# A change to a kernel

A Trainium2 kernel in raw Bass. Each change is traced through the code before it is run; then its result is given, and at the end why.

## The inputs

From the reference program:

~~~python
D_MODEL = 1024
BATCH = 1
SEQ = 256
DEPTH = 1
CTX_LEN = 256
GRID_W = 64
N_HEADS = 8
HEAD_DIM = 64
D_ATTN = N_HEADS * 2 * HEAD_DIM
D_HYENA = D_MODEL
SHORT_CONV = 3
FILTER_EMB = 33
FILTER_ORDER = 64
DECAY_TARGET = 1e-2
FAST_DECAY_PCT = 0.3
SLOW_DECAY_PCT = 1.5
D_FF = 2816
ROPE_THETA = 10000.0
Q_BLOCK = 128
N_MOD = 9
N_PROJ = 3 * D_HYENA + 3 * D_ATTN + 2 * D_MODEL
SPLITS = (3 * D_HYENA, 3 * D_HYENA + D_ATTN, 3 * D_HYENA + 2 * D_ATTN, 3 * D_HYENA + 3 * D_ATTN)
EPS = 1e-6
RWKV_HEAD = 64
RWKV_HEADS = 8
RWKV_DIM = RWKV_HEADS * RWKV_HEAD
W_LORA = 64
A_LORA = 64
G_LORA = 128
DECAY_SCALE = math.exp(-0.5)
LNX_EPS = 64e-5
ATT_HEADS = 8
ATT_KV_HEADS = 2
ATT_HEAD = 64
ATT_DIM = ATT_HEADS * ATT_HEAD
KV_DIM = ATT_KV_HEADS * ATT_HEAD
WINDOW = 128
BLOCK = 128
NEG_INF = -1e30
N_EXPERTS = 16
CAPACITY_FACTOR = 2
EXPERT_FF = 1024
NORM_EPS = 1e-6
RWKV_COLS = 3 * RWKV_DIM + G_LORA + 2 * W_LORA + 2 * A_LORA
_drawn_inputs = setup_inputs
def setup_inputs(seed=0):
    out = dict(first_inputs(seed))
    for name, value in second_inputs(seed + 1).items():
        if name != "x":
            out[name + "_2"] = value
    return out
def setup_inputs(seed=0):
    import zlib
    import numpy as np
    out = dict(_drawn_inputs(seed))
    spreads = {}
    factors = {'norm_g': 3.218,
     'hy_conv_b': 47.46,
     'filt_b1': 5.152,
     'filt_b2': 4.894,
     'filt_b3': 3.166,
     'filt_freq': 8.0,
     'lambda_q1': 5.025,
     'lambda_k1': 7.134,
     'subln_g': 92.349,
     'w_up_f_2': 3.54,
     'w_up_b_2': 3.886,
     'k_k_2': 200.0,
     'ln_x_b_2': 7.825,
     'attn_sink_2': 14.864,
     'a_up_f_2': 2.703,
     'a_up_b_2': 2.935,
     'k_a_2': 3.783,
     'ln_x_w_2': 2.955}
    for name, (base, spread) in spreads.items():
        noise = np.random.default_rng([zlib.crc32(name.encode()), seed]).standard_normal(out[name].shape)
        drawn = base * np.exp(spread * noise) if base else spread * noise
        out[name] = jnp.asarray(drawn.astype(out[name].dtype))
    for name, factor in factors.items():
        out[name] = (out[name] * factor).astype(out[name].dtype)
    return out
~~~

## The kernel

This version passes the check below. Parts that the changes do not touch are left out, as marked.

~~~python
import math
import numpy as np
import concourse.bass as bass
from concourse import mybir
from contextlib import ExitStack
P = 128
D = 1024
T = 256
KD = D // P
D_FF = 2816
FT = D_FF // P
N_MOD = 9
HEADS = 8
N_EXP = 16
CAP = 2 * T // N_EXP
FFT = 2 * T
SLAB = 16 * P
# ... lines 18 to 21 left out
ADA_TURN = 4
IN_TURNS = 5
# ... lines 24 to 30 left out
EX_STEPS = 42
GROUP = 4
N_GROUPS = N_EXP // GROUP
# ... lines 34 to 50 left out
DENSE = [("ffn1_in", FT), ("ffn1_out", 22), ("z", 12), ("qk", 8), ("v", 4), ("gates", 8),
         ("hyout", 4), ("daout", 4), ("wo", 8), ("ffn2_in", FT), ("ffn2_out", 22), ("rwkv", 18.5 + 12)]
# ... lines 53 to 55 left out
for _name, _count in DENSE:
    SLAB0[_name] = _at
    _at += _count
# ... lines 59 to 65 stand in the diff
          ("ffn2_in", {0: 1, 1: 1, 2: 1, 3: 1, 5: 1, 6: 1}), ("ffn2_seven", {0: 10, 1: 10, 2: 9, 3: 9}), ("ffn2_out", _rot(16)),
          ("shift", {0: 4, 1: 3, 2: 3, 3: 3, 5: 1, 6: 1}), ("kkn", {5: 1, 6: 1}), ("lora", {7: 3, 5: 3, 6: 2}),
          ("aq", {b: 1 for b in (7, 5, 6, 0, 1, 2)}), ("toks", {5: 3, 6: 3})]
# ... lines 69 to 72 left out
STAGES += [("gn", {0: 1, 1: 1, 2: 1, 3: 1, 5: 2, 6: 2}), ("batt", {0: 4, 1: 4, 5: 4, 6: 4, 7: 4}),
           ("gates2", _rot(12, (2, 3))), ("proja", _rot(8)), ("projr", _rot(8)), ("wout", _rot(16)),
           ("route", {7: 1, 0: 1, 1: 1, 2: 1}), ("htok", {5: 2, 6: 2}), ("gather0", {5: 1, 6: 1}),
           ("moe", {0: 2 * N_GROUPS, 1: 2 * N_GROUPS, 2: 2 * N_GROUPS, 3: 2 * N_GROUPS,
                     5: 3 * N_GROUPS - 1, 6: 3 * N_GROUPS - 1, 7: N_GROUPS})]
# ... lines 78 to 87 left out
    i, q_ = at
    return a * q_ + b if i is None else i * (4 * a) + (a * (2 + q_) + b)
def set_count(at, a, b=0):
    i, q_ = at
    return a * (q_ // 2) + b if i is None else i * (2 * a) + (a * (1 + q_ // 2) + b)
EARLY = (0, 1, 2, 3, 5, 6)
EARLY_PAIRS = len(EARLY) // 2
# ... lines 95 to 108 left out
def constants():
# ... lines 110 to 118 left out
    out["decay"] = decay.reshape(2, P, D).transpose(1, 0, 2).reshape(P, 2 * D).copy()
    tt = np.arange(T)[:, None].astype(np.float64)
    ff = np.arange(T)[None, :].astype(np.float64)
    re = np.cos(2 * np.pi * tt * ff / FFT)
    im = -np.sin(2 * np.pi * tt * ff / FFT)
    last = (-1.0) ** np.arange(T)
    fu = np.concatenate([re, im], axis=1)
    fu[:, T] = last
    out["Fu"] = fu.reshape(2, P, 2 * T).transpose(1, 0, 2).reshape(P, 4 * T).astype(f32)
    alt = re[:, :P].copy()
    alt[:, 0] = last
    out["Falt"] = alt.reshape(2, P, P).transpose(1, 0, 2).reshape(P, 2 * P).astype(f32)
    inv = np.concatenate([2 * re.T, 2 * im.T], axis=0) / FFT
    inv[0] = 1.0 / FFT
    inv[T] = last / FFT
    out["Finv"] = inv.reshape(4, P, T).transpose(1, 0, 2).reshape(P, 4 * T).astype(f32)
    p = np.arange(P)
    pos = np.arange(T)
# ... lines 137 to 146 stand in the diff
    headbc = np.zeros((HEADS, HEADS, P), f32)
    for j in range(HEADS):
        headsel[:, j, j] = 1.0
        headbc[j, j, :] = 1.0
    adasel = np.zeros((P, 4), f32)
    for half in range(2):
        for par in range(2):
# ... lines 154 to 160 stand in the diff
    lev = []
    for flip in (False, True):
        for lv in range(N_LEV):
# ... lines 164 to 166 left out
            lev.append(np.concatenate([full[:H, :H], full[H:, H:]], axis=0))
    q = np.arange(2)[None, :, None] * P + p[:, None, None]
    rel = np.abs(np.arange(T)[None, None, :] - q).astype(np.float64)
    dist = np.where(rel <= 128, -rel, -1e33)
# ... lines 171 to 177 stand in the diff
    return w.reshape(k // P, P, n // P, P).transpose(2, 0, 1, 3)
def slabs(b):
    b = b.reshape(-1, P, P)
    pad = -len(b) % 16
    if pad:
        b = np.concatenate([b, np.zeros((pad, P, P), b.dtype)])
    return b.reshape(-1, 16, P, P).transpose(0, 2, 1, 3).reshape(-1, P, SLAB)
def wide(w, n=256):
    return w.reshape(KD, P, -1, n).transpose(2, 1, 0, 3).reshape(-1, P, KD * n)
def k_pairs(w):
    return w.reshape(KD // 2, 2, P, D).transpose(0, 2, 1, 3).reshape(KD // 2, P, SLAB)
def cols(v):
    return v.reshape(-1, P).T
def pad_rows(v):
    return np.concatenate([v, np.zeros((P - v.shape[0], v.shape[1]), v.dtype)], axis=0)
def lay_out(inp):
# ... lines 194 to 205 left out
    qcols = np.concatenate([np.arange(1920 + 64 * h, 1920 + 64 * h + 64) for h in order])
    arows = np.concatenate([np.arange(64 * h, 64 * h + 64) for h in order])
    bq = blocks(w2[:, qcols])
    second = np.concatenate([
        *(b2[i:i + 1].reshape(-1, P, P) for i in RW_TILES), bq.reshape(-1, P, P), b2[19:37].reshape(-1, P, P),
        blocks(g["w_proj_attn_2"][0][arows]).reshape(-1, P, P), blocks(g["w_proj_rwkv_2"][0]).reshape(-1, P, P),
        *(blocks(g["w_out_2"][0]).reshape(-1, P, P) for _ in range(2))])
    dense = np.concatenate([
        slabs(f1), *(slabs(blocks(g["w_ff_out"][0, 0])) for _ in range(2)), slabs(blocks(w_in[:, :5 * D])),
        wide(w_in[:, 5 * D:6 * D]), slabs(blocks(w_in[:, 6 * D:])), slabs(blocks(g["w_hy_out"][0])),
        slabs(blocks(g["w_da_out"][0])), *(slabs(blocks(g["w_o"][0])) for _ in range(2)),
        slabs(ffn_in(g["w_ff_in"][0, 1])), *(slabs(blocks(g["w_ff_out"][0, 1])) for _ in range(2)), slabs(second)])
    assert dense.shape == (N_DENSE, P, SLAB), dense.shape
    gate, up, down = (np.stack([k_pairs(w) for w in g[n][0]]).reshape(N_GROUPS, GROUP, KD // 2, P, SLAB).swapaxes(1, 2)
                      for n in ("exp_w_gate_2", "exp_w_up_2", "exp_w_down_2"))
# ... lines 221 to 228 stand in the diff
    tokens = np.concatenate([xT, cT], axis=2).transpose(1, 0, 2).reshape(P, KD * 2 * T)
    cond = np.stack([cols(g["c"][0]), cols(g["c_ctx"])], axis=2).reshape(P, KD * 2)
    cond_wide = np.broadcast_to(np.concatenate([g["c"][0], g["c_ctx"]])[None, :], (P, 2 * D))
    def mu(v):
        return v.reshape(15, P)[RW_TILES].T
    cw = g["hy_conv_w"][0]
    parts = {
        "b_ada": cols(g["b_ada"][0]), "g": cols(g["norm_g"][0]), "cw0": cols(cw[0]), "cw1": cols(cw[1]),
        "cw2": cols(cw[2]), "cb": cols(g["hy_conv_b"][0]), "hyb": cols(g["hy_bias"][0]), "subg": cols(g["subln_g"][0]),
        "fb": np.tile(np.stack([g["filt_b1"][0], g["filt_b2"][0], g["filt_b3"][0]], axis=1), (2, 1)),
        "ffreq": np.tile(g["filt_freq"][0][:, None], (2, 1)),
        "lam": pad_rows(np.stack([g["lambda_q1"][0], g["lambda_q2"][0], g["lambda_k1"][0], g["lambda_k2"][0]], axis=1)),
        "nmix": cols(g["norm_mix_g_2"][0]), "mup": mu(g["mu_prev_2"][0]), "mun": mu(g["mu_next_2"][0]),
        "w0": np.concatenate([cols(g["w0_f_2"][0]), cols(g["w0_b_2"][0])], axis=1),
        "a0": np.concatenate([cols(g["a0_f_2"][0]), cols(g["a0_b_2"][0])], axis=1),
        "kk": cols(g["k_k_2"][0]), "ka": cols(g["k_a_2"][0]), "rk": cols(g["r_k_2"][0].reshape(-1)),
# ... lines 245 to 262 left out
def build(nc, dram, out_dram):
# ... lines 264 to 267 left out
    mult, add, sub, mx_op, mn_op = ALU.mult, ALU.add, ALU.subtract, ALU.max, ALU.min
    ds = bass.ds
    ctx = ExitStack()
    with ctx:
        def sb(name, shape):
            return ctx.enter_context(nc.sbuf_tensor(name, shape, fp32))
        def sem(name):
            return ctx.enter_context(nc.semaphore(name))
        PAGE = 2048
        N_PAGES = 23
        arena = sb("arena", [P, N_PAGES * PAGE])
        def page(at, words, a=None):
            lo = int(at * PAGE)
# ... lines 281 to 290 left out
        ex_step = [page(i, GROUP * SLAB) for i in (19, 15, 0, 11)]
        ex_flat = [page(i, SLAB) for i in EX_PAGES]
        col_sb = sb("col_sb", [P, N_COLS])
        small = sb("small", [P, N_SMALL])
# ... lines 295 to 300 left out
        ex_late = [[page(5, D), page(5.5, D)], [page(6, D), page(6.5, D)], [page(4.5, D), sil[:, :]],
                   [page(8, D), page(8.5, D)], [page(10.5, D), sq[:, :]]]
# ... lines 303 to 311 left out
        def c(name, j=0, n=1):
            return col_sb[:, COL0[name] + j:COL0[name] + j + n]
# ... lines 314 to 323 stand in the diff
        cond_v = cond_s[:, :].rearrange("p (k r) -> p k r", r=32)
        sil_v = sil[:, :].rearrange("p (s n) -> p s n", n=512)
# ... lines 326 to 334 left out
        hid1 = page(8, FT * 512, 512)
# ... lines 336 to 352 left out
        rope = page(19.5, 512, 256)
# ... lines 354 to 385 left out
        US = page(8, 15 * 256, 256)
# ... lines 387 to 441 left out
        OHT = rstd[:, T:2 * T]
# ... lines 443 to 445 left out
        hidT = page(5.5, 1024, P)
        ys4 = page(8.5, 1024)
# ... lines 448 to 453 left out
        raw_v = raw[:, :].rearrange("p (s n) -> p s n", n=256)
        ps = [ctx.enter_context(nc.psum_tensor(f"bank{i}", [P, 512], fp32)) for i in range(8)]
        slab_loaded = [sem(f"slab_loaded{i}") for i in range(RING)]
        slab_started = sem("slab_started")
        ex_loaded = [sem(f"ex_loaded{i}") for i in range(EX_RING)]
        ex_late_in = [sem(f"ex_late_in{i}") for i in range(EX_LATE)]
        ex_next_in = [sem(f"ex_next_in{i}") for i in range(3)]
        ex_step_in = [sem(f"ex_step_in{i}") for i in range(4)]
        ex_last_in = sem("ex_last_in")
        ex_started = sem("ex_started")
        full = [sem(f"full{i}") for i in range(8)]
        evac = [sem(f"evac{i}") for i in range(8)]
        head_in = [sem(f"head_in{j}") for j in range(KD)]
        consts_in = sem("consts_in")
# ... lines 468 to 524 left out
        y_ready = sem("y_ready")
        nm_ready = sem("nm_ready")
        p_ready = sem("p_ready")
# ... lines 528 to 534 stand in the diff
        kksq_ready = sem("kksq_ready")
        ss_ready = sem("ss_ready")
        nrm_ready = sem("nrm_ready")
# ... lines 538 to 573 left out
        def take(pe, stage, b, k):
            v = FILLS[stage][b] + k
            if not (isinstance(v, int) and v == 0):
                pe.wait_ge(evac[b], v)
        def got(eng, stage, b, k):
            eng.wait_ge(full[b], FILLS[stage][b] + k + 1)
        def evacuated(eng, stage, b, k):
            eng.wait_ge(evac[b], FILLS[stage][b] + k + 1)
# ... lines 582 to 584 left out
            def do(self, ins):
                self.n += 1
                ins.then_inc(self.s, 1)
            def settle(self):
                self.eng.wait_ge(self.s, self.n)
        class Stream:
# ... lines 591 to 593 left out
            def block(self):
                first = self.at == 0
                if first:
                    s = self.slab % self.n
                    self.eng.wait_ge(self.loaded[s], 16 * (self.slab // self.n + 1) + self.turn)
# ... lines 599 to 603 left out
            def whole(self, slots):
                assert self.at == 0
                s = self.slab % self.n
                self.eng.wait_ge(self.loaded[s], 16 * (self.slab // self.n + 1) + self.turn)
# ... lines 608 to 615 left out
        def scatter_fills(i, last):
            k = i * 3 + (1 if last else 2)
            return (2, i * 2 + 1), (3, i * 2 + 1), (5, k), (6, k)
        @block.sync
        def _(sp):
            sp.dma_start(cond[:, :], dram["cond"]).then_inc(cols_in, 16)
            sp.dma_start(col_sb[:, :], dram["cols"]).then_inc(cols_in, 16)
            sp.dma_start(small[:, :], dram["small"]).then_inc(consts_in, 16)
# ... lines 624 to 636 left out
            def expert(*slots):
                for s in slots:
                    sp.dma_start(ex_flat[s], dram["experts"][s]).then_inc(ex_loaded[s], 16)
            def expert_late(n):
                for par in range(2):
                    sp.dma_start(ex_late[n][par], dram["experts"][EX_RING + n][:, par * D:par * D + D]).then_inc(ex_late_in[n], 16)
# ... lines 643 to 678 left out
            for n in range(3):
                sp.wait_ge(ex_started, 2 * GROUP)
                sp.dma_start(ex_next[n], dram["experts"][EX_RING + EX_LATE + n]).then_inc(ex_next_in[n], 16)
            def step(j, weights, used):
                sp.wait_ge(ex_started, used)
                sp.dma_start(ex_step[j], weights).then_inc(ex_step_in[j], 16)
            for j, used in enumerate((3, 4, 5, 7)):
                step(j, dram["experts_ring"][j], GROUP * used)
            rounds = (EX_STEPS - 1) // 4 - 1
            with sp.Fori(1, 1 + rounds) as i:
                for j in range(4):
                    step(j, dram["experts_ring"][ds(i * 4 + j, 1), :, :].rearrange("s p n -> (s p) n"),
# ... lines 691 to 700 stand in the diff
            sp.wait_ge(out_stored, 64)
        @block.gpsimd
        def _(pool):
# ... lines 704 to 708 left out
            for n, op in enumerate((add, sub)):
                nc.gpsimd.tensor_tensor(w4_parts[n], w4[:, 0:D], w4[:, D:2 * D], op).then_inc(w4_ready, 1)
# ... lines 711 to 781 left out
        def _(pe):
# ... lines 783 to 794 left out
            def stat(r, j, n):
                ready, used, at = sums(r)
                pe.wait_ge(ready, KD * at + j + 1)
                if j == 0:
                    pe.wait_ge(evac[4], norm_fill(r))
                mm(ps[4][:, 0:n], lhsT=ones, rhs=square_slot(r, j, n), start=j == 0, stop=j == 7)\
                    .then_inc(used if j < 7 else full[4], 1)
            def stat_of_sum(r, n):
# ... lines 803 to 805 left out
                mm(ps[4][:, 0:n], lhsT=ones, rhs=sum_slot(r, n), start=True, stop=True).then_inc(full[4], 1)
# ... lines 807 to 813 left out
            def ada_sums(stage, k, kp):
                if kp == 0:
                    take(pe, stage, 7, k)
                pe.wait_ge(head_in[4 * k + kp], 16)
                slab = head_flat[4 * k + kp]
# ... lines 819 to 851 left out
            mm(ps[5][:, 0:2], lhsT=ones[0:64, :], rhs=tiny[0:64, 0:2], start=True, stop=True).then_inc(full[5], 1)
# ... lines 853 to 864 left out
            def filter_spectrum(tiles_):
                for n in tiles_:
# ... lines 867 to 870 left out
                    for kt in range(2):
                        lhs = Falt[:, kt, :] if part == 4 else Fu[:, kt, part * P:part * P + P]
# ... lines 873 to 898 left out
            def in_plain(at, started=True):
                slot = st.slab % RING
                w, a = ring[slot], SETS[at[1] % 2][0]
                pe.wait_ge(slab_loaded[slot], 16 * (st.slab // RING + 1) + st.turn)
# ... lines 903 to 929 left out
            def ffn1_in():
# ... lines 931 to 938 left out
                pe.wait_ge(in_hid, FT)
# ... lines 940 to 945 left out
            def seven(at):
# ... lines 947 to 949 left out
                pe.wait_ge(slab_loaded[slot], 16 * (st.slab // RING + 1) + st.turn)
# ... lines 951 to 987 left out
            ffn1_in()
            for t in range(2 * KD):
                take(pe, "ffn1_out", t % 4, t // 4)
                product(ps[t % 4][:, 0:T], FT, lambda k: x_then_ctx(t, k), full[t % 4])
# ... lines 992 to 1003 stand in the diff
                take(pe, "ut", 5 + half, n // 2)
                for q_ in range(4):
# ... lines 1006 to 1008 left out
            def values(stage, s):
                slot = st.slab % RING
                pe.wait_ge(slab_loaded[slot], 16 * (st.slab // RING + 1))
# ... lines 1012 to 1019 left out
                st.slab += 1
# ... lines 1021 to 1049 left out
            def hyena_out(ks):
                for k in ks:
                    w, first = st.block()
                    ins = mm(ps[4][:, 0:T], lhsT=w, rhs=hy[:, k, :], start=k == 0, stop=k == KD - 1)
# ... lines 1054 to 1060 stand in the diff
            for hd in range(HEADS):
                if hd + 1 < HEADS:
                    scores(hd + 1)
# ... lines 1064 to 1379 left out
            for i in range(2):
                take(pe, "gn", i, 0)
                mm(ps[i][:, :], lhsT=blk, rhs=page(5.5 + 0.25 * i, 512), start=True, stop=True).then_inc(full[i], 1)
# ... lines 1383 to 1481 left out
            def gather(stage, k, i, lo=0, hi=KD):
                for f in range(lo, hi):
                    half, q_ = divmod(f, 4)
                    if q_ == 0:
                        take(pe, stage, 5 + half, k)
                    for tt in range(2):
                        ins = mm(ps[5 + half][:, q_ * P:q_ * P + P], lhsT=htok[:, tt, f * P:f * P + P],
                                 rhs=OH[:, tt, ds(i * P, P)], start=tt == 0, stop=tt == 1)
                    if q_ == 3:
                        ins.then_inc(full[5 + half], 1)
# ... lines 1492 to 1494 left out
            gather("gather0", 0, 0, 0, 6)
            def expert_slab(n):
                if n < EX_RING:
                    pe.wait_ge(ex_loaded[n], 16)
                    return ex_flat[n][:, 0:D], ex_flat[n][:, D:2 * D]
                if n < EX_RING + EX_LATE:
                    pe.wait_ge(ex_late_in[n - EX_RING], 32)
                    return ex_late[n - EX_RING]
# ... lines 1503 to 1525 stand in the diff
                                     rhs=slab[e][par][:, half * 512:half * 512 + 512],
                                     start=kp == 0 and par == 0, stop=kp == KD // 2 - 1 and par == 1)
                            if par == half == e == 0:
                                ins.then_inc(ex_started, GROUP)
                        if kp == KD // 2 - 1 and par == 1:
                            ins.then_inc(full[banks[half]], 1)
            def group(i, last=False, first=False):
                take(pe, "moe", 2, i * 2)
                take(pe, "moe", 3, i * 2)
                for kp in range(KD // 2):
                    if kp == 2:
                        if first:
                            gather("gather0", 0, 0, 6, KD)
                        pe.wait_ge(evac[6], FILLS["moe"][6] + i * 3)
                    if kp > 0:
                        group_product((0, 1), kp, xg, i, 2 * kp)
                    group_product((2, 3), kp, xg, i, 2 * kp + 1)
                pe.wait_ge(group_choice, i + 1)
                take(pe, "moe", 7, i)
# ... lines 1545 to 1547 left out
                for half in range(2):
                    evacuated(pe, "moe", 2 + half, i * 2)
                    take(pe, "moe", 5 + half, i * 3)
                    for q_ in range(4):
# ... lines 1552 to 1575 stand in the diff
                group_product((0, 1), 0, xg, i, 0)
            evacuated(pe, "gather0", 5, 0)
            gate_start(0)
            group(0, first=True)
            with pe.Fori(1, N_GROUPS - 1) as i:
                evacuated(pe, "moe", 5, i * 3 - 2)
                gate_start(i)
                group(i)
# ... lines 1584 to 1591 stand in the diff
            act.dma_start(filt, dram["filt"]).then_inc(filters_in, 16)
            act.dma_start(zT, dram["zT"]).then_inc(filters_in, 16)
            act.dma_start(w4, dram["w4"]).then_inc(w4_in, 16)
# ... lines 1595 to 1605 left out
            def root(r, n):
                act.wait_ge(full[4], norm_fill(r) + 1)
                A(sd[:, 0:n], ps[4][:, 0:n], ACT.Sqrt, bias=eps[:, 0:1], scale=1.0 / D).then_inc(evac[4], 1)
# ... lines 1609 to 1622 left out
            def filter_spectrum(tiles_):
                for n in tiles_:
                    half, part = n // 5, n % 5
                    got(act, "kdft", n % 4, n // 4)
                    A(Kspec[:, part, half * 512:half * 512 + 512], ps[n % 4][:, :], ACT.Copy,
                      scale=nobwd0 if part == 2 else 1.0).then_inc(evac[n % 4], 1)
# ... lines 1629 to 1635 left out
            act.dma_start(page(19.5, 512), dram["rope"]).then_inc(spectra_in, 16)
# ... lines 1637 to 1661 left out
            def ada_load(t, i, turn=0):
                at = i * ADA_TURN + (t + ADA_RING + turn * ADA_TURN)
                act.wait_ge(ada_used, i * (ADA_TURN + 1) + (t + 2 + turn * (ADA_TURN + 1)))
# ... lines 1665 to 1697 left out
            for t in range(1, 3):
                leave("ffn1_out", 3, y1, t, T)
            root(2, T)
            for t in range(3, KD):
                leave("ffn1_out", 3, y1, t, T)
# ... lines 1703 to 1713 left out
                    square(4, n - 4, X[:, n - 4, T:2 * T], T)
                elif n == 13:
                    root(4, T)
# ... lines 1717 to 1723 stand in the diff
            for n in range(16):
                s, tt = n // 4, n % 4
                got(act, *(("v", tt, s) if s < 3 else ("v_end", tt, 0)))
# ... lines 1727 to 1735 left out
            def exps(hd, banks):
                act.wait_ge(nm_ready, hd + 1)
                o = 4 * (hd % 2)
                for b in banks:
# ... lines 1740 to 1848 left out
            for k in range(3):
# ... lines 1850 to 1853 left out
                for b in (5, 6):
                    got(act, "toks", b, k)
                    dst = Vtok[:, b - 5, :] if k == 0 else toks[:, 2 * (k - 1) + b - 5, :]
                    A(dst, ps[b][:, :], ACT.Copy).then_inc(evac[b], 1)
# ... lines 1858 to 1863 left out
            for s in range(2):
# ... lines 1865 to 1873 left out
                for d in range(2):
                    if s:
                        got(act, "tail0", 2 + d, 0)
                    for par in range(1 + s):
                        b = 2 + 4 * d + par
                        got(act, f"wv{s}", b, 0)
                        if s:
                            dst, src = Wsb[d].rearrange("p (j r) n -> p j r n", r=2)[:, :, par, :], ps[b][:, 0:256].rearrange("p (j n) -> p j n", n=64)
                        else:
                            dst, src = Wsb[d], ps[b][:, :].rearrange("p (h n) -> p h n", n=64)
                        A(dst, src, ACT.Copy).then_inc(evac[b], 1)
# ... lines 1885 to 1941 left out
            for lo, hi in ((2, KD), (KD, 2 * KD)):
                A(gates2[:, lo:hi, :], gates2[:, lo:hi, :], ACT.Sigmoid).then_inc(gates_ready, 1)
# ... lines 1944 to 1948 left out
            for half in range(2):
# ... lines 1950 to 1957 left out
                A(sd[:, half:half + 1], ps[4][:, 0:1], ACT.Sqrt, bias=eps[:, 0:1], scale=1.0 / D).then_inc(evac[4], 1)
# ... lines 1959 to 1966 left out
            def group(i, last=False):
# ... lines 1968 to 1974 left out
                A(hidT[:, 0:4, :], ps[5][:, :].rearrange("p (k n) -> p k n", n=P), ACT.Copy).then_inc(evac[5], 1)
                got(act, "moe", 0, i * 2 + 1)
                A(ys4[:, 0:512], ps[0][:, :], ACT.Copy).then_inc(evac[0], 1)
# ... lines 1978 to 1990 left out
        def _(dve):
            V = nc.vector
# ... lines 1993 to 2012 left out
            def normalise_steps(src, dst, parts):
                scaled = []
                def step(j):
# ... lines 2016 to 2025 left out
            def normalise(src, dst, parts):
# ... lines 2027 to 2033 left out
                step = normalise_steps(src, dst, parts)
                for j in range(KD + 1):
                    step(j)
            def residual_steps(y, lo, n, gn_, src, dst):
                scaled = []
                def step(j):
# ... lines 2040 to 2042 left out
                    if j:
                        dve.wait_ge(dve_step, scaled[j - 1])
                        tt_(dst[:, j - 1, lo:lo + n], src[:, j - 1, lo:lo + n], y[:, j - 1, lo:lo + n], add).then_inc(x_ready, 1)
                return step
            def residual(stage, y, lo, n, gn_, src, dst):
# ... lines 2048 to 2050 left out
                step = residual_steps(y, lo, n, gn_, src, dst)
                for j in range(KD + 1):
                    step(j)
            def weight_sums(at, slab):
                s, slot = at[1] % 2, slab % RING
                w = ring[slot]
                turn = 0 if at[0] is None else at[0] * 16
                dve.wait_ge(slab_loaded[slot], turn + 16 * (slab // RING + 1))
# ... lines 2059 to 2087 left out
            V.tensor_copy(tiny[:, 2:4], ps[5][:, 0:2]).then_inc(evac[5], 1)
# ... lines 2089 to 2094 left out
            def ada_sums(stage, k):
                got(dve, stage, 7, k)
                V.tensor_copy(ada_rows[:, :], ps[7][:, :]).then_inc(evac[7], 1)
# ... lines 2098 to 2113 left out
            V.memset(ada_acc[:, :], 0.0).then_inc(ada_used, 1)
# ... lines 2115 to 2133 left out
            def ada_tile(t, i, turn=0, scratch=sq):
                w = ada_ring[t]
                dve.wait_ge(ada_in[t], i * 16 + 16 * (turn + 1))
                dve.wait_ge(ada_used, i * (ADA_TURN + 1) + (t + 1 + turn * (ADA_TURN + 1)))
                stt(scratch[:, :], w, 1.0, cond_wide[:, 0:D], mult, mult, accum_out=ada_acc[:, 2 * t:2 * t + 1])
                stt(w, w, 1.0, cond_wide[:, D:2 * D], mult, mult, accum_out=ada_acc[:, 2 * t + 1:2 * t + 2]).then_inc(ada_used, 1)
            def ada_bias(i, turn=0):
                first, n = i * ADA_TURN + (turn * ADA_TURN + N_HEAD_MODS * KD), ADA_TURN
                dve.wait_ge(ada_used, i * (ADA_TURN + 1) + (ADA_TURN + 1) * (turn + 1))
# ... lines 2143 to 2196 left out
            def seven_sums(at):
                s, slab = at[1] % 2, SLAB0["ffn2_in"] + EARLY_PAIRS + at[1]
                w = ring[slab % RING]
                dve.wait_ge(slab_loaded[slab % RING], at[0] * 16 + 16 * (slab // RING + 1))
# ... lines 2201 to 2251 left out
            V.reciprocal(tiny[:, 8:16], tiny[:, 8:16]).then_inc(kn_ready, 1)
# ... lines 2253 to 2260 left out
            def ada_late(n):
                turn = IN_TURNS + n // ADA_TURN
# ... lines 2263 to 2285 left out
            for n in range(24):
                b, dst = n % 4, (x0, u, zv)[n // 8][:, n % 8, :]
                dve.wait_ge(z_scaled, n + 1)
                do(stt(dst[:, 1:T], ps[b][:, 0:T - 1], c("cw0", n), dst[:, 1:T], mult, add))
                settle()
                stt(dst[:, 0:T - 1], ps[b][:, 1:T], c("cw2", n), dst[:, 0:T - 1], mult, add).then_inc(evac[b], 1)
                if n >= 16:
                    evacuated(dve, "z", b, n // 4)
                    tt_(u[:, n - 16, :], u[:, n - 16, :], dst, mult).then_inc(hyena_ready, 1)
                if n == 0:
                    inverse_root(3, T)
                    for b_ in range(4):
                        evacuated(dve, "ffn1_out", b_, 3)
# ... lines 2299 to 2301 left out
                    settle()
                if 1 <= n <= KD + 1:
# ... lines 2304 to 2322 stand in the diff
                V.tensor_copy(utok[:, kt, half * 512:half * 512 + 512], ps[5 + half][:, :]).then_inc(evac[5 + half], 1)
            for i in range(4):
                j, half = i // 2, i % 2
                o = slice(half * 512, half * 512 + 512)
# ... lines 2327 to 2383 left out
            V.reciprocal(fh[0:HEADS, 0:T], fh[0:HEADS, T:2 * T]).then_inc(hr_ready, 1)
# ... lines 2385 to 2447 left out
            def shifted(t):
                b, dst = shift_at(t)[0], US[:, t, :]
# ... lines 2450 to 2452 left out
                stt(dst[:, 0:T - 1], ps[b][:, 1:T], c("mun", t), dst[:, 0:T - 1], mult, add).then_inc(evac[b], 1)
# ... lines 2454 to 2459 left out
            def kk_sums():
# ... lines 2461 to 2465 left out
                V.tensor_copy(tiny[:, 0:1], nrm[:, 0:1]).then_inc(ss_ready, 1)
# ... lines 2467 to 2529 left out
            for s in range(2):
                for d in range(2):
                    for hd in range(HEADS):
# ... lines 2533 to 2535 left out
                        V.copy_predicated(AM[:, 8 * d + hd, :], keep_bits[:, d, :], ps[b][:, :]).then_inc(evac[b], 1)
# ... lines 2537 to 2548 left out
                for lv in range(1, N_LEV):
                    for d in range(2):
# ... lines 2551 to 2556 left out
                        for dst, b, k in ((Xw[:, 8 * d:8 * d + 8, :], bx, lv), (XT[:, 8 * d:8 * d + 8, :], bt, lv - 1)):
                            got(dve, f"inv{s}", b, k)
                            tt_(dst, dst, ps[b][:, :].rearrange("p (i n) -> p i n", n=H), sub).then_inc(evac[b], 1)
                got(dve, f"tail{s}", 3, 0)
                ts_(nU[1], ps[3][:, :].rearrange("p (h n) -> p h n", n=64), -1.0, None, mult).then_inc(evac[3], 1)
                for d in range(2):
# ... lines 2563 to 2566 left out
                    if s == 0:
                        b = 5 * d + 1
                        V.tensor_copy(w_c, y_ps).then_inc(evac[5 * d], 1)
# ... lines 2570 to 2676 left out
            for i in range(CAP // 8):
                do(V.max(top, work if i else affT))
                settle()
                if i + 1 < CAP // 8:
                    V.match_replace(work, top, work if i else affT, -1.0).then_inc(topk_round, 1)
# ... lines 2682 to 2701 left out
            V.tensor_copy(xg[:, 4:8, :], ps[6][:, :].rearrange("p (k n) -> p k n", n=P)).then_inc(evac[6], 1)
            dve.wait_ge(oh_ready, 3)
            evacuated(dve, "route", 2, 0)
            def group(i, last=False):
                for tt in range(2):
                    ins = tt_(OHW_g[:, tt, :].rearrange("p (e r) -> p e r", r=CAP), per_expert[tt][:, ds(i * GROUP, GROUP), :],
                              aff[:, tt, ds(i * GROUP, GROUP)].unsqueeze(2).to_broadcast([P, GROUP, CAP]), mult)
                ins.then_inc(group_choice, 1)
                for half in range(2):
                    o = slice(half * 512, half * 512 + 512)
                    evacuated(dve, "moe", half, i * 2)
                    got(dve, "moe", 2 + half, i * 2)
                    tt_(hid[:, o], msil[:, o], ps[2 + half][:, :], mult).then_inc(evac[2 + half], 1)
                got(dve, "moe", 7, i)
# ... lines 2716 to 2727 stand in the diff
            with dve.Fori(0, N_GROUPS - 1) as i:
                group(i)
            group(N_GROUPS - 1, last=True)
# ... lines 2731 to 2748 left out
~~~

## The check

Each version is built for the chip and then run in the instruction-level simulator with its race detector on. The run must end, and the outputs must be finite and agree with the reference within bounds. A version can fail by a data race, a semaphore race, a deadlock, NaN or inf, wrong values, a read of memory that it has not written, or a refusal by the build. The simulator fills memory that was never written with NaN and refuses most reads of bytes that still belong to an earlier tile.

## Change 1, to the kernel above

~~~diff
--- before.py
+++ after.py
@@ -59,7 +59,7 @@
 def _rot(n, banks=(0, 1, 2, 3)):
     return {b: len(range(i, n, len(banks))) for i, b in enumerate(banks)}
 STAGES = [("mlp", {5: 3}), ("lam", {5: 1}), ("ada_head", {7: 2, 6: 2}), ("w4", _rot(8)), ("kdft", _rot(10)),
-          ("norm0", {4: 1}), ("ffn1_in", {b: FT // 2 for b in range(8)}), ("ffn1_out", _rot(16)), ("z", _rot(24)), ("qk", _rot(16)), ("ut", {5: 2, 6: 2}), ("v", _rot(12)),
+          ("norm0", {4: 1}), ("ffn1_in", {b: FT // 2 for b in range(8)}), ("ffn1_out", _rot(16)), ("z", _rot(24)), ("qk", {**_rot(16), 5: 8, 6: 8}), ("ut", {5: 2, 6: 2}), ("v", _rot(12)),
           ("uspec", {0: 2, 1: 2, 2: 2, 3: 2}), ("v_end", _rot(4)), ("yinv", _rot(8)), ("gates", _rot(16)),
           ("att", {0: 8, 1: 8, 2: 8, 3: 8, 5: 8, 6: 8, 7: 8}), ("onorm", {5: 1, 0: 1, 1: 1, 2: 1, 3: 1}),
           ("daout", _rot(8)), ("wo", _rot(16)),
@@ -137,10 +137,15 @@
     invf = (f32(10000.0) ** (-np.arange(0, 32, 2, dtype=f32) / f32(32))).astype(f32)
     rc = np.where(((p % 64) // 32 == 0)[:, None], (pos // 64)[None, :], (pos % 64)[None, :]).astype(f32)
     ang = (rc * invf[p % 16][:, None]).astype(f32)
-    turn = np.where(p % 32 < 16, -1.0, 1.0).astype(f32)[:, None]
-    out["rope"] = np.concatenate([np.cos(ang), turn * np.sin(ang)], axis=1).astype(f32)
+    out["rope"] = np.concatenate([np.cos(ang), np.sin(ang)], axis=1).astype(f32)
     eye = np.eye(P, dtype=f32)
     blk = (p[:, None] // 64 == p[None, :] // 64).astype(f32)
+    perm = np.zeros((P, P), f32)
+    for m in range(P):
+        if m % 32 < 16:
+            perm[m + 16, m] = -1.0
+        else:
+            perm[m - 16, m] = 1.0
     nobwd0 = np.ones((P, 1), f32)
     nobwd0[0] = 0.0
     headsel = np.zeros((P, HEADS, HEADS), f32)
@@ -154,7 +159,7 @@
             for r in range(2):
                 adasel[32 * (2 * half + par) + r, 2 * half + r] = 1.0
     iota = np.broadcast_to(np.arange(1, CAP + 1, dtype=f32), (P, CAP))
-    out["small"] = np.concatenate([eye, np.ones((P, P), f32), blk, nobwd0, headsel.reshape(P, 64), iota, adasel], axis=1)
+    out["small"] = np.concatenate([eye, np.ones((P, P), f32), blk, perm, nobwd0, headsel.reshape(P, 64), iota, adasel], axis=1)
     out["headbc"] = headbc.reshape(HEADS, HEADS * P)
     s, u = p[:, None], p[None, :]
     keep = [np.concatenate([a, b, a, b], axis=1) for a, b in (((s < u), (s <= u)), ((s > u), (s >= u)))]
@@ -171,7 +176,7 @@
     eye2 = np.concatenate([np.eye(H), np.eye(H)], axis=0)
     out["masks"] = np.concatenate([*keep, *lev, eye2, dist.reshape(P, 2 * T)], axis=1).astype(f32)
     return out
-N_SMALL = 3 * P + 1 + 64 + CAP + 4
+N_SMALL = 4 * P + 1 + 64 + CAP + 4
 N_MASKS = 2 * 4 * P + 2 * N_LEV * H + H + 2 * T
 def blocks(w):
     k, n = w.shape
@@ -221,8 +226,9 @@
     gate_up = np.stack([gate, up], axis=2).reshape(N_GROUPS, -1, P, SLAB)
     experts = np.concatenate([gate_up, down.reshape(N_GROUPS, -1, P, SLAB)], axis=1).reshape(-1, P, SLAB)
     experts_ring = experts[EX_SINGLE:].reshape(EX_STEPS, GROUP, P, 2, D).transpose(0, 2, 1, 3, 4).copy()
-    experts_ring[-1] = experts_ring[-1].reshape(P, GROUP, 2, D).transpose(0, 2, 1, 3).reshape(P, GROUP, 2, D)
     experts_ring = experts_ring.reshape(EX_STEPS, P, GROUP * SLAB)
+    last_down = experts[-4 * GROUP:].reshape(2, 2, GROUP, P, 2, 2, D // 2)
+    experts_ring[-4:] = last_down.transpose(5, 0, 3, 1, 4, 2, 6).reshape(4, P, GROUP * SLAB)
     experts = experts[:EX_SINGLE]
     xT = g["x"][0].T.reshape(KD, P, T)
     cT = g["ctx"][0].T.reshape(KD, P, T)
@@ -314,10 +320,11 @@
         ident = small[:, 0:P]
         ones = small[:, P:2 * P]
         blk = small[:, 2 * P:3 * P]
-        nobwd0 = small[:, 3 * P:3 * P + 1]
-        headsel = small[:, 3 * P + 1:3 * P + 65].rearrange("p (h m) -> p h m", m=HEADS)
+        perm = small[:, 3 * P:4 * P]
+        nobwd0 = small[:, 4 * P:4 * P + 1]
+        headsel = small[:, 4 * P + 1:4 * P + 65].rearrange("p (h m) -> p h m", m=HEADS)
         headbc = page(19, HEADS * P, P)[0:HEADS]
-        iota = small[:, 3 * P + 65:N_SMALL - 4]
+        iota = small[:, 4 * P + 65:N_SMALL - 4]
         adasel = small[:, N_SMALL - 4:N_SMALL]
         ada_rows = sd
         mods_v = mods[:, :].rearrange("p (m j r) -> p m j r", m=N_MOD, r=2)
@@ -528,7 +535,6 @@
         osq_ready = sem("osq_ready")
         hr_ready = sem("hr_ready")
         mix_ready = sem("mix_ready")
-        turned = sem("turned")
         us_scaled = sem("us_scaled")
         act_us = sem("act_us")
         kkr_ready = sem("kkr_ready")
@@ -691,10 +697,10 @@
                          i * (4 * GROUP) + GROUP * (4 + j))
             step(0, dram["experts_ring"][EX_STEPS - 2], GROUP * (EX_STEPS + 2))
             sp.wait_ge(ex_started, GROUP * (EX_STEPS + 3))
-            for par in range(2):
-                o = slice(par * GROUP * D, par * GROUP * D + GROUP * D)
+            for n, (lo, hi) in enumerate(((0, 2), (2, 3), (3, 4))):
+                o = slice(lo * SLAB, hi * SLAB)
                 sp.dma_start(ex_step[1][:, o], dram["experts_ring"][EX_STEPS - 1][:, o])\
-                    .then_inc(ex_last_in if par else ex_step_in[1], 16)
+                    .then_inc(ex_last_in if n else ex_step_in[1], 16)
             for q_ in range(4):
                 sp.wait_ge(out_ready, q_ + 1)
                 sp.dma_start(out_dram[:, 512 * q_:512 * q_ + 512], page(8 + q_ / 4, 512)).then_inc(out_stored, 16)
@@ -992,12 +998,20 @@
                 first_norms(t)
             pe.wait_ge(spectra_in, 64)
             tiles("z", 24, KD, lambda k: h1[:, k, 0:T], T, norm=1, after=ctx_norms)
+            def rotate(n):
+                evacuated(pe, "qk", n % 4, n // 4)
+                take(pe, "qk", 5 + n % 2, n // 2)
+                mm(ps[5 + n % 2][:, 0:T], lhsT=perm, rhs=raw_v[:, n % 2, :], start=True, stop=True)\
+                    .then_inc(full[5 + n % 2], 1)
             for n in range(16):
                 w_n = T if n < 8 else 512
                 if n == 8:
                     pe.wait_ge(h_ready, 3 * KD)
                 take(pe, "qk", n % 4, n // 4)
                 product(ps[n % 4][:, 0:w_n], KD, lambda k: h1[:, k, 0:w_n], full[n % 4])
+                if n:
+                    rotate(n - 1)
+            rotate(15)
             pe.wait_ge(hyena_ready, 8)
             for n in range(4):
                 kt, half = n // 2, n % 2
@@ -1054,7 +1068,8 @@
                     if first:
                         ins.then_inc(slab_started, 1)
                 return ins
-            pe.wait_ge(turned, 16)
+            evacuated(pe, "qk", 5, 7)
+            evacuated(pe, "qk", 6, 7)
             for b in range(4):
                 evacuated(pe, "v_end", b, 0)
             scores(0)
@@ -1503,23 +1518,34 @@
                 n -= EX_RING + EX_LATE
                 pe.wait_ge(ex_next_in[n], 16)
                 return ex_next[n][:, 0:D], ex_next[n][:, D:2 * D]
-            def step_slabs(i, step, final):
+            def step_slabs(i, step):
                 if isinstance(i, int):
                     i, step = 0, 12 * i + step
                     if step < EX_SINGLE // GROUP:
                         return [expert_slab(GROUP * step + e) for e in range(GROUP)]
                 turn, j = divmod(step - EX_SINGLE // GROUP, 4)
                 pe.wait_ge(ex_step_in[j], i * 48 + 16 * (turn + 1))
-                if final:
-                    return [[ex_step[j][:, (GROUP * par + e) * D:(GROUP * par + e) * D + D] for par in range(2)]
-                            for e in range(GROUP)]
                 return [[ex_step[j][:, (2 * e + par) * D:(2 * e + par) * D + D] for par in range(2)]
                         for e in range(GROUP)]
-            def group_product(banks, kp, lhs, i, step, final=False):
-                slab = step_slabs(i, step, final)
+            def last_down(half):
+                take(pe, "moe", half, (N_GROUPS - 1) * 2 + 1)
+                for kp in range(KD // 2):
+                    turn, j = divmod(EX_STEPS - 4 + 2 * half + kp // 2, 4)
+                    if kp % 2 == 0:
+                        pe.wait_ge(ex_step_in[j], 16 * (turn + 1))
+                    for par in range(2):
+                        if half and kp == KD // 2 - 1:
+                            pe.wait_ge(ex_last_in, 16 * (par + 1))
+                        for e in range(GROUP):
+                            o = ((kp % 2 * 2 + par) * GROUP + e) * (D // 2)
+                            ins = mm(ps[half][32 * e:32 * e + 32, :], lhsT=hidT[:, 2 * kp + par, CAP * e:CAP * e + CAP],
+                                     rhs=ex_step[j][:, o:o + D // 2], start=kp == par == 0, stop=kp == KD // 2 - 1 and par == 1)
+                            if kp % 2 == par == e == 0:
+                                ins.then_inc(ex_started, GROUP)
+                ins.then_inc(full[half], 1)
+            def group_product(banks, kp, lhs, i, step):
+                slab = step_slabs(i, step)
                 for par in range(2):
-                    if final and par:
-                        pe.wait_ge(ex_last_in, 16)
                     for half in range(2):
                         for e in range(GROUP):
                             ins = mm(ps[banks[half]][32 * e:32 * e + 32, :], lhsT=lhs[:, 2 * kp + par, CAP * e:CAP * e + CAP],
@@ -1552,24 +1578,38 @@
                         f = 4 * half + q_
                         ins = nc.tensor.transpose(ps[5 + half][:, q_ * P:q_ * P + P], hid[:, f * P:f * P + P], ident)
                     ins.then_inc(full[5 + half], 1)
+                def scatter(half):
+                    evacuated(pe, "moe", half, i * 2 + 1)
+                    evacuated(pe, "moe", 7, i)
+                    for n in (2 * half, 2 * half + 1):
+                        b, k = scatter_fills(i, last)[n]
+                        take(pe, "moe", b, k)
+                        for q_ in range(2):
+                            dt = 2 * n + q_
+                            ins = mm(ps[b][:, q_ * T:q_ * T + T], lhsT=ys4[:, dt * P:dt * P + P],
+                                     rhs=OHT, start=True, stop=True)
+                        ins.then_inc(full[b], 1)
+                if last:
+                    for half in range(2):
+                        evacuated(pe, "moe", 5 + half, i * 3)
+                    last_down(0)
+                    scatter(0)
+                    for j in range(4):
+                        stat(15, j, T)
+                    last_down(1)
+                    scatter(1)
+                    for j in range(4, KD):
+                        stat(15, j, T)
+                    return
                 take(pe, "moe", 0, i * 2 + 1)
                 take(pe, "moe", 1, i * 2 + 1)
                 for kp in range(KD // 2):
                     if kp % 2 == 0:
                         evacuated(pe, "moe", 5 + kp // 2, i * 3)
-                    group_product((0, 1), kp, hidT, i, 8 + kp, last and kp == 3)
-                if not last:
-                    gather("moe", i * 3 + 1, i + 1)
-                evacuated(pe, "moe", 0, i * 2 + 1)
-                evacuated(pe, "moe", 1, i * 2 + 1)
-                evacuated(pe, "moe", 7, i)
-                for n, (b, k) in enumerate(scatter_fills(i, last)):
-                    take(pe, "moe", b, k)
-                    for q_ in range(2):
-                        dt = 2 * n + q_
-                        ins = mm(ps[b][:, q_ * T:q_ * T + T], lhsT=ys4[:, dt * P:dt * P + P],
-                                 rhs=OHT, start=True, stop=True)
-                    ins.then_inc(full[b], 1)
+                    group_product((0, 1), kp, hidT, i, 8 + kp)
+                gather("moe", i * 3 + 1, i + 1)
+                scatter(0)
+                scatter(1)
             def gate_start(i):
                 take(pe, "moe", 0, i * 2)
                 take(pe, "moe", 1, i * 2)
@@ -1584,8 +1624,6 @@
             evacuated(pe, "moe", 5, 3 * N_GROUPS - 5)
             gate_start(N_GROUPS - 1)
             group(N_GROUPS - 1, last=True)
-            for j in range(KD):
-                stat(15, j, T)
         @block.scalar
         def _(act):
             A = nc.scalar.activation
@@ -1717,7 +1755,7 @@
             for n in range(16):
                 got(act, "qk", n % 4, n // 4)
                 if n >= 2:
-                    act.wait_ge(turned, n - 1)
+                    evacuated(act, "qk", 5 + n % 2, n // 2 - 1)
                 if n >= 8:
                     A(kT[:, n - 8, T:2 * T], ps[n % 4][:, T:2 * T], ACT.Copy)
                 A(raw_v[:, n % 2, :], ps[n % 4][:, 0:T], ACT.Copy).then_inc(evac[n % 4], 1)
@@ -2304,19 +2342,17 @@
                     ctx_residual(n - 1)
                 elif 14 <= n <= 14 + KD:
                     ctx_normalise(n - 14)
-            halves_swapped = [(lane + 16) % 32 for lane in range(32)]
             for n in range(16):
+                b = 5 + n % 2
                 dst = q_sb[:, n, :] if n < 8 else kT[:, n - 8, 0:T]
-                evacuated(dve, "qk", n % 4, n // 4)
+                got(dve, "qk", b, n // 2)
                 if n >= 2:
-                    dve.wait_ge(turned, n - 1)
+                    evacuated(dve, "qk", b, n // 2 - 1)
                 r = rt[:, (n % 2) * T:(n % 2) * T + T]
-                do(V.stream_shuffle(r, raw_v[:, n % 2, :], halves_swapped))
+                do(tt_(r, ps[b][:, 0:T], rope[:, 1, :], mult))
                 do(tt_(dst, raw_v[:, n % 2, :], rope[:, 0, :], mult))
                 settle()
-                do(tt_(r, r, rope[:, 1, :], mult))
-                settle()
-                tt_(dst, dst, r, add).then_inc(turned, 1)
+                tt_(dst, dst, r, add).then_inc(evac[b], 1)
             for n in range(4):
                 kt, half = n // 2, n % 2
                 got(dve, "ut", 5 + half, kt)
@@ -2716,12 +2752,16 @@
                 V.tensor_copy(OHT, ps[7][:, 0:T]).then_inc(evac[7], 1)
                 got(dve, "moe", 6, i * 3)
                 V.tensor_copy(hidT[:, 4:8, :], ps[6][:, :].rearrange("p (k n) -> p k n", n=P)).then_inc(evac[6], 1)
-                got(dve, "moe", 1, i * 2 + 1)
-                V.tensor_copy(ys4[:, 512:1024], ps[1][:, :]).then_inc(evac[1], 1)
+                def second_half_out():
+                    got(dve, "moe", 1, i * 2 + 1)
+                    V.tensor_copy(ys4[:, 512:1024], ps[1][:, :]).then_inc(evac[1], 1)
                 if not last:
+                    second_half_out()
                     got(dve, "moe", 6, i * 3 + 1)
                     V.tensor_copy(xg[:, 4:8, :], ps[6][:, :].rearrange("p (k n) -> p k n", n=P)).then_inc(evac[6], 1)
                 for n, (b, k) in enumerate(scatter_fills(i, last)):
+                    if last and n == 2:
+                        second_half_out()
                     got(dve, "moe", b, k)
                     tt_(x[:, 2 * n:2 * n + 2, :], x[:, 2 * n:2 * n + 2, :], ps[b][:, :].rearrange("p (j n) -> p j n", n=T),
                         add).then_inc(evac[b], 1)
~~~

### Trace

1. Hunks in order.
 - STAGES "qk" gains banks 5 and 6, 8 fills each.
 - "rope" sine loses its sign; a P×P `perm` is built.
 - "small" gains `perm`; N_SMALL grows by P.
 - experts_ring's last four steps get a new layout, replacing the change to the last step alone.
 - SBUF views of `small` shift by P.
 - Semaphore `turned` is removed.
 - The last expert load splits into three DMAs (ranges 0–2, 2–3, 3–4 of SLAB).
 - PE gains `rotate(n)` on banks 5/6.
 - The PE wait before `scores(0)` becomes evac[5] and evac[6].
 - `last_down`, `scatter` and the `stat(15)` placement change on PE.
 - ACT's raw_v guard moves from `turned` to evac[5/6].
 - DVE's rope reads PSUM instead of using stream_shuffle.
 - DVE's bank 1 evacuation is deferred in the last group.

2. Fill table. `rotate(n)` uses bank 5+n%2, k=n//2, so n=0..15 gives k=0..7 on each: 8 fills, matching `{**_rot(16), 5: 8, 6: 8}`. Banks 0–3 keep 4 each. Each fill has one `full` increment (the mm) and one `evac` increment (`tt_(dst, dst, r, add).then_inc(evac[b], 1)`). The following "ut" stage takes 5/6 from a base raised by 8, so the counts agree.

3. Is the rotation the same function? The matmul gives out[m] = sum_p perm[p,m]·raw[p]. For m%32<16, out[m] = −raw[m+16]; otherwise raw[m−16]. The old code had shuffled[(lane+16)%32] times turn −1 for p%32<16. The products are equal with plain sin. `rope` is viewed as `page(19.5, 512, 256)`, so `rope[:, 1, :]` is the sine half.

4. Does `small` stay consistent? Order: eye, ones, blk, perm, nobwd0 (1), headsel (64), iota (CAP=32), adasel (4). Width: 4·128+1+64+32+4 = 613. Views: perm 384:512, nobwd0 512, headsel 513:577, iota 577:609, adasel 609:613. All match. The growth is 512 bytes per partition. Arena is 23·2048·4 = 188416 bytes; the remaining tensor sizes are left out, so no total can be formed, and growth is small.

5. Handshake for qk, first trips. PE product n=0 goes to bank 0 and n=1 to bank 1, then rotate(0): `evacuated(pe,"qk",0,0)` waits ACT's copy into raw_v[0], then takes bank 5 k=0. ACT n=0 waits full[0] and copies to raw_v[:,0]; n=1 copies to raw_v[:,1]. ACT n=2 waits `evacuated(act,"qk",5,0)`, the DVE's final add for n=0. That add follows the rope product by settle, and the mult reading raw_v has finished by settle. PE's read of raw_v[0] finished before full[5], which DVE waited for. So ACT's overwrite is ordered after both readers.

6. Could the n=8..15 copy break anything? ACT's `A(kT[:, n - 8, T:2 * T], ...)` has no increment, followed by the raw_v copy that increments evac. ACT executes in order and this pair is unchanged. PE's take of bank n%4 k=1 at n=4 needs evac from ACT n=0, available. At n=4 PE has done rotate(0..2) and ACT n=2 needs DVE n=0, which needs rotate(0), issued after product 1. At rotate(2), issued after product 3, ACT n=2 needs DVE n=0, done. No cycle. rotate(15) needs ACT 15, which needs DVE 13, which needs rotate(13): earlier on PE.

7. DVE reads. `got(dve,"qk",b,n//2)` implies PE waited on ACT's evac for raw_v[n%2]; the DVE also reads raw_v itself without waiting on ACT. The old code waited `evacuated(dve, "qk", n % 4, n // 4)`. The order is ACT evac → PE wait → matmul → full[5] → DVE, a transitive chain over semaphores, so it is ordered. `r` alternates slots of rt; for n>=2, `evacuated(dve,"qk",b,n//2-1)` waits the add of n−2, the last reader of that slot. Two `do` ops then settle; the add reads dst and r. `tt_(r, ps[b], rope)` has one PSUM input, which is legal. Bank 5 is read by DVE; PE's next write takes evac[5]. Clean.

8. Banks 5/6 before: "ut" and the first qk fill. `take(pe,"qk",5,0)` waits the count of all earlier stage fills, including ffn1_in's evacuations. "ut" waits for all 8 qk evacuations. Before `scores(0)`, `evacuated(pe,"qk",5,7)` and `(6,7)` cover n=14 and n=15. Are adds for earlier n ordered by that? The DVE runs n in order; evac[5] reaching 8 increments covers all even n and evac[6] all odd n. Full coverage.

   Was `turned` used elsewhere? All printed uses are in the diff and removed; unseen lines cannot be judged.

9. experts_ring host layout. `experts[-16:]` is the last group's down matrices: group order swapaxes(1,2) makes (kp, e). Reshape to (2,2,GROUP,P,2,2,D//2) = (kpHi, kpLo, e, p, par, half, col). transpose(5,0,3,1,4,2,6) = (half, kpHi, p, kpLo, par, e, col), reshaped to (4, P, 8192): index = 2·half+kpHi. PE uses `EX_STEPS - 4 + 2 * half + kp // 2` and offset ((kp%2·2+par)·GROUP+e)·512. Matches. Size 2·2·4·512 = 8192 = GROUP·SLAB. The `experts` on the right is still the full array, since the slice to EX_SINGLE comes after. `.copy()` was made before the reshape, so it is writable.

10. Ring slots. EX_STEPS=42: steps 38..41 give j=2,3,0,1 and turn 9,9,10,10. SP loads rounds = 41//4−1 = 9: first 4 steps, Fori 1..9 gives steps 4..39, then step 40 into slot 0 and 41 into slot 1. ex_step_in[j] for step 38: 16·10. Matches 16·(turn+1). For step 41: ex_step_in[1] gets 16·11 from the first part only.
    The last DMA pieces: 0–2 SLAB = words 0..4095 = kpLo 0 (par 0,1: 2·4·512 = 4096). Piece 2–3 is kpLo 1 par 0, piece 3–4 par 1. In last_down, half=1 kp=3: par 0 waits ex_last_in 16, par 1 waits 32.

11. Do two DMAs on one semaphore matter? Both pieces of ex_last_in are issued back to back with no wait between: `.then_inc(ex_last_in if n else ex_step_in[1], 16)`. PE waits `ex_last_in >= 16` meaning piece n=1 has landed. The Trainium skill, on why a DMA increments by 16, warns that with two DMAs in flight on one semaphore a wait for the first multiple can pass through the second's early engine completions. Here value 16 can be made of, say, 10 of piece 1 and 6 of piece 2, while par 0's columns 4096..6143 are still partly unwritten. No line orders piece 2's issue after piece 1: SP has no wait between them. A wait that different increments can meet.

12. Was that present before? The old code had only one DMA on ex_last_in and a wait of 16, so the count was unambiguous. cols_in and filters_in also take several DMAs, but the printed lines do not show a wait at an intermediate value there; ex_late_in waits 32 for its two, the full sum. The new intermediate wait of 16 with 32 outstanding is different in kind.

13. Remaining: ex_started. In last_down, each kp%2==0 start, par=e=0 increments GROUP: kp 0 and 2 per half, four increments, same four steps as before. But the increment marks the start of a step, and SP's slot reuse counts `GROUP * (EX_STEPS + 3)` for slot 1 at step 41; the old step 37's last reads precede step 38's start, in the same numbering. MATMULs complete in program order, so reuse stays ordered.

14. last group banks. last_down(0) takes bank 0, scatter(0) waits evac[0] (ACT copies ys4 0:512) and bank 7, then banks 2, 3 with fill i·2+1. DVE adds n=0,1, then second_half_out waits full[1], which PE raises in last_down(1) after stat(15, 0..3). Stats need squares of x tiles 0..3 made from adds n=0,1, done before. scatter(1) uses ys4 512:1024 after evac[1], banks 5/6 with k=3i+1. Stat accumulates in bank 4 across last_down(1), which writes bank 1: different bank, so its bits survive. No cycle is seen.

15. Weighing. The rope rewrite, layout, banks and deadlock checks close; riskiest there is raw_v reuse, closed by `evacuated(act, "qk", 5 + n % 2, n // 2 - 1)`. The standing fault is `pe.wait_ge(ex_last_in, 16 * (par + 1))` at par 0, which increments of either of two unordered DMAs can meet. The forecast is a semaphore race flagged there, with the matching unordered read of the weights as its consequence.

Verdict before the run: it fails with a semaphore race (chance of passing: 12 in 100).

### Result

The version failed with a semaphore race.

~~~text
SemaphoreRace: PE (I-6995) waits for semaphore $133 ex_last_in >= 16, which can be met by SP (I-262) (incremented it to 16) and also by SP (I-263) (incremented it to 32): on hardware the wait may pass after either.
~~~

## Trying a fix

Step 11 found it: SP (I-262) and SP (I-263) are pieces n = 1 and n = 2, both in flight on `ex_last_in`. The par 0 wait for 16 needs the first piece alone, so each piece must have its own semaphore. No other printed wait of the change counts part of a shared total.

~~~diff
--- before.py
+++ after.py
@@ -467,5 +467,5 @@
         ex_next_in = [sem(f"ex_next_in{i}") for i in range(3)]
         ex_step_in = [sem(f"ex_step_in{i}") for i in range(4)]
-        ex_last_in = sem("ex_last_in")
+        ex_last_in = [sem(f"ex_last_in{i}") for i in range(2)]
         ex_started = sem("ex_started")
         full = [sem(f"full{i}") for i in range(8)]
@@ -701,5 +701,5 @@
                 o = slice(lo * SLAB, hi * SLAB)
                 sp.dma_start(ex_step[1][:, o], dram["experts_ring"][EX_STEPS - 1][:, o])\
-                    .then_inc(ex_last_in if n else ex_step_in[1], 16)
+                    .then_inc(ex_last_in[n - 1] if n else ex_step_in[1], 16)
             for q_ in range(4):
                 sp.wait_ge(out_ready, q_ + 1)
@@ -1536,5 +1536,5 @@
                     for par in range(2):
                         if half and kp == KD // 2 - 1:
-                            pe.wait_ge(ex_last_in, 16 * (par + 1))
+                            pe.wait_ge(ex_last_in[par], 16)
                         for e in range(GROUP):
                             o = ((kp % 2 * 2 + par) * GROUP + e) * (D // 2)
~~~

Each semaphore now gets one DMA's 16, and its wait asks for exactly that, so no other increment can meet it. `par` 0 waits for words 4096 to 6143 and `par` 1 for the rest. The added semaphore takes the place of the removed `turned`, so the count is that of the passing kernel. The remaining risk is a hidden fault: the squares for `stat(15)` may now be written while `hidT` is still read, and their slots are left out. Chance of passing: 87 in 100.

The patched version passed the check.

The run confirms that with one semaphore per piece both waits are accepted and no second fault shows in the check; the patched version was not run on a chip. The patch cures the fault and gives up nothing: all three copies may still overlap. "each piece must have its own semaphore" is too strong, since an SP wait between the copies would also do. The forecast's risk over `stat(15)` squares guessed at left-out lines.

## Why change 1 failed

The deciding rule comes from the DMA page of the Trainium skill as well as from the message. Each engine adds its own part of the 16, so two DMAs sharing a semaphore can fill an early count before the first has fully landed. That page reports stale reads measured on trn2, so a run on a chip can go wrong: PE may multiply weights that have not arrived. Before the change one copy counted on this semaphore, which protected the wait for 16.

The trace in hindsight. Step 11 decided it, and step 12 holds on the old code's single DMA there.

The patched version keeps the rest of the change, so its pass settles for the checker the matters closed in steps 5 to 10, 13 and 14; it says nothing about the chip. Step 4 could form no space total because tensor sizes are left out, and the pass settles that the version builds. Step 8 on `turned` and step 12 on `cols_in` and `filters_in` rested partly on left-out lines.

To carry over. When several DMAs count on one semaphore, as after a load is split, check every wait below the full total. Unless the later DMA is issued only after the earlier one has completed, each DMA that is waited for separately needs its own semaphore.
